# A change to a kernel

A Trainium2 kernel in Tile. Each change is traced through the code before it is run; then its result is given, and at the end why.

## The inputs

From the reference program:

~~~python
D_MODEL = 1024
BATCH = 1
SEQ = 2048
DEPTH = 1
CHUNK = 64
N_LEFT_CHUNKS = 8
A_HEADS = 8
A_HEAD_DIM = 64
A_WIDTH = A_HEADS * A_HEAD_DIM
REL_CLIP = 128
R_HEADS = 8
R_KEY_DIM = 64
R_VAL_DIM = 128
R_QK_WIDTH = R_HEADS * R_KEY_DIM
R_V_WIDTH = R_HEADS * R_VAL_DIM
ROPE_BASE = 10000.0
NORM_EPS = 1e-6
GN_EPS = 1e-5
NEG_INF = -1e30
IN_SPLITS = (A_WIDTH, A_WIDTH, A_WIDTH, A_WIDTH, R_QK_WIDTH, R_QK_WIDTH, R_V_WIDTH, R_V_WIDTH, D_MODEL, D_MODEL)
IN_WIDTH = 4 * A_WIDTH + 2 * R_QK_WIDTH + 2 * R_V_WIDTH + 2 * D_MODEL
kernel_name = "hybrid_chunk_attn_retention_gated"
_drawn_inputs = setup_inputs
def setup_inputs(seed: int = 0) -> dict:
    key = jax.random.key(seed)
    ks = jax.random.split(key, 10)
    x = jax.random.normal(ks[0], (BATCH, SEQ, D_MODEL), jnp.float32)
    norm_gain = 1.0 + 0.01 * jax.random.normal(ks[1], (DEPTH, D_MODEL), jnp.float32)
    w_in = jax.random.normal(ks[2], (DEPTH, D_MODEL, IN_WIDTH), jnp.float32) * D_MODEL ** -0.5
    rel_bias = 0.5 * jax.random.normal(ks[3], (DEPTH, A_HEADS, 2 * REL_CLIP + 1), jnp.float32)
    gn_gain = 1.0 + 0.01 * jax.random.normal(ks[4], (DEPTH, R_V_WIDTH), jnp.float32)
    w_out_attn = jax.random.normal(ks[5], (DEPTH, A_WIDTH, D_MODEL), jnp.float32) * A_WIDTH ** -0.5
    w_out_ret = jax.random.normal(ks[6], (DEPTH, R_V_WIDTH, D_MODEL), jnp.float32) * R_V_WIDTH ** -0.5
    w_out = jax.random.normal(ks[7], (DEPTH, D_MODEL, D_MODEL), jnp.float32) * D_MODEL ** -0.5
    final_gain = 1.0 + 0.01 * jax.random.normal(ks[8], (D_MODEL,), jnp.float32)
    return {"x": x, "norm_gain": norm_gain, "w_in": w_in, "rel_bias": rel_bias,
            "gn_gain": gn_gain, "w_out_attn": w_out_attn, "w_out_ret": w_out_ret,
            "w_out": w_out, "final_gain": final_gain}
def setup_inputs(seed=0):
    import zlib
    import numpy as np
    out = dict(_drawn_inputs(seed))
    spreads = {}
    factors = {'norm_gain': 7.951, 'rel_bias': 5.108, 'gn_gain': 8.0, 'final_gain': 5.996}
    for name, (base, spread) in spreads.items():
        noise = np.random.default_rng([zlib.crc32(name.encode()), seed]).standard_normal(out[name].shape)
        drawn = base * np.exp(spread * noise) if base else spread * noise
        out[name] = __import__('jax').numpy.asarray(drawn.astype(out[name].dtype))
    for name, factor in factors.items():
        out[name] = (out[name] * factor).astype(out[name].dtype)
    return out
~~~

## The kernel

This version passes the check below. Parts that the changes do not touch are left out, as marked.

~~~python
from collections import deque
from contextlib import ExitStack
import numpy as np
import concourse.bass as bass
import concourse.tile as tile
from concourse import mybir
from concourse._compat import with_exitstack
from concourse.masks import make_identity
F32 = mybir.dt.float32
F32R = mybir.dt.float32r
BF16 = mybir.dt.bfloat16
I32 = mybir.dt.int32
AF = mybir.ActivationFunctionType
ALU = mybir.AluOpType
AX = mybir.AxisListType
PSUM = bass.MemoryType.PSUM
DRAM = bass.MemoryType.DRAM
P = 128
SEQ = 2048
DM = 1024
CHUNK = 64
HEADS = 8
HD = 64
DV = 128
B = 512
NB = SEQ // B
T = 256
WIN = 640
ROPE_BASE = 10000.0
NORM_EPS = 1e-6
GN_EPS = 1e-5
MASK = 1e30
RSQRT_MAGIC = 1597463007.0
C_QA, C_KA, C_VA, C_GA = 0, 512, 1024, 1536
C_QR, C_KR, C_VR, C_GR = 2048, 2560, 3072, 4096
# ... lines 36 to 41 stand in the diff
SUMS = 3
LO_LAG = 4
CS = 6
E_PROJ = 23
E_ATT = 16
E_RET = 22
E_MRG = 23
PR_BUFS = 4
ATT_FILLS = (1.0, 1.0)
PV_LAG = 3
RET_FILLS = (2.1, 2.3)
ROT_LATE = 10
PUT = 6
RAW_LEADS = (9, 8)
TR_LATER = 16
YR_FROM = 14
YR_EVERY = 8
ONE = 31
@with_exitstack
def hybrid_kernel(
    ctx: ExitStack,
    tc: tile.TileContext,
    x: bass.AP,
    norm_gain: bass.AP,
    w_in: bass.AP,
    rel_rev: bass.AP,
    gn_gain: bass.AP,
    w_out_attn: bass.AP,
    w_out_ret: bass.AP,
    w_out: bass.AP,
    final_gain: bass.AP,
    rot_k: bass.AP,
    rot_q: bass.AP,
    dmask: bass.AP,
    kdecay: bass.AP,
    onehot: bass.AP,
    out: bass.AP,
):
    nc = tc.nc
    gammas = [1.0 - 2.0 ** (-5.0 - h) for h in range(HEADS)]
    const = ctx.enter_context(tc.tile_pool(name="const", bufs=1))
    res = ctx.enter_context(tc.tile_pool(name="res", bufs=1))
    wp = ctx.enter_context(tc.tile_pool(name="wp", bufs=1))
    small = ctx.enter_context(tc.tile_pool(name="small", bufs=4))
    ps_acc = ctx.enter_context(tc.tile_pool(name="ps_acc", bufs=4, space=PSUM))
    dram = ctx.enter_context(tc.tile_pool(name="dram", bufs=1, space=DRAM))
    phase = [None]
    epool, xpool = [None], [None]
    def r32(ap):
        return ap.bitcast(F32)
    def ACC(name):
        return ps_acc.tile([P, 512], F32, tag="acc", name=name)
    def C(name, dt=F32):
        return wp.tile([P, 512], dt, tag="c", bufs=CS, name=name)
    def E(name, dt=F32, shape=(P, 512)):
        return epool[0].tile(list(shape), dt, tag="e", name=name)
    def TR(name):
        return xpool[0].tile([P, 512], F32, tag="tr", name=name)
    def D(name, shape, dt=F32):
        return dram.tile(list(shape), dt, name=name)
    def open_phase(name, e_bufs, tr_bufs=0):
        st = ExitStack()
        phase[0] = st
        epool[0] = st.enter_context(tc.tile_pool(name=f"e_{name}", bufs=e_bufs, reuse_waits="tile"))
        if tr_bufs:
            xpool[0] = st.enter_context(
                tc.tile_pool(name=f"tr_{name}", bufs=tr_bufs, space=PSUM, reuse_waits="tile")
            )
        return st
# ... lines 111 to 123 left out
    dma = Ordered(nc.sync).dma_start
# ... lines 125 to 135 left out
    cscr = [D(f"cs_{m}", [4, P, B]) for m in range(7)]
# ... lines 137 to 156 left out
    def rsqrt(v, y, tmp, hv):
# ... lines 158 to 162 left out
        if v.shape[-1] == 1:
# ... lines 164 to 167 left out
        for _ in range(3):
            dve.tensor_tensor(tmp, y, hv, ALU.mult)
            dve.tensor_tensor(tmp, tmp, y, ALU.mult)
            dve.scalar_tensor_tensor(y, tmp, 1.5, y, ALU.add, ALU.mult)
    def split(dst_h, dst_l, src, eng=None):
        act.copy(dst_h, src)
        (eng or dve).tensor_tensor(dst_l, src, r32(dst_h), ALU.subtract)
    PRODUCTS = [(0, "b11", "x"), (4, "t2", "y"), (5, "t3", "v"), (1, "b21", "x"),
                (3, "t1", "z"), (2, "t4", "w"), (6, "b22", "z")]
    def to_parts(m, k, t, eng=None):
        split(R[m][0][:, k, :], R[m][1][:, k, :], t, eng)
    steps = [0]
    deferred = []
    order = [0]
    credit = [0.0]
    ahead = [0]
    limit = [1 << 30]
    hooks = {}
    def later(n, fn):
        order[0] += 1
        deferred.append((steps[0] + n, order[0], fn))
        deferred.sort(key=lambda e: e[:2])
    def put(lag, dst, src):
        later(lag, lambda: dma(dst, src))
    def soon(n, fn):
        later(n, fn) if ahead[0] else fn()
    def flush():
        while deferred:
            deferred.pop(0)[2]()
    class Chunk:
        def __init__(self, job, c):
            self.job, self.c = job, c
            self.raw, self.parts, self.b = None, {}, None
            self.ps, self.started, self.done, self.got = {}, set(), set(), {}
        def load(self, js=None):
            self.raw = self.raw or []
            for j in range(self.job.kh) if js is None else js:
                raw = wp.tile([P, 4, T], F32, tag="raw", bufs=RAWS, name=f"raw_{self.job.name}_{self.c}_{j}")
                (dma if self.job.resident else act.dma_start)(raw, self.job.stream(self.c, j))
                self.raw.append(raw)
        def half(self, j, c):
            if self.job.paired[self.c]:
                return self.raw[j].rearrange("p k (i h c) -> p k h i c", i=4, h=2)[:, :, c]
            return self.raw[j][:, :, c * P:(c + 1) * P]
        def shaped(self, t):
            return t.rearrange("p k (i c) -> p k i c", i=4) if self.job.paired[self.c] else t
        def make(self, key, src, eng):
            name = f"{self.job.name}_{self.c}_{key}"
            ws = [wp.tile([P, 4, P], F32R, tag="p", bufs=PARTS, name=f"w{i}_{name}") for i in "hl"]
            wh, wl = (self.shaped(w) for w in ws)
            act.copy(wh, src)
            soon(LO_LAG if strict[0] else 0, lambda: eng.tensor_tensor(wl, src, r32(wh), ALU.subtract))
            self.parts[key] = ws
        def matmuls(self, o, ws, rs, start, stop):
            for k in range(4):
                mm = lambda a, b, first, last: pe.matmul(
                    o, a[:, k, :], b[:, k, :], start=first, stop=last, skip_group_check=True
                )
                mm(ws[0], rs[0], start and k == 0, False)
                mm(ws[0], rs[1], False, False)
                mm(ws[1], rs[0], False, stop and k == 3)
                if k < 3:
                    yield
        def bank(self, name):
            if name not in self.ps:
                self.ps[name] = ACC(f"ps_{self.job.name}_{self.c}_{name}")
            return self.ps[name]
    SUMS_OF = (("t1", "b12", "b11"), ("t2", "b22", "t1"), ("t3", "b12", "b22"), ("t4", "b21", "t2"))
# ... lines 236 to 241 stand in the diff
        def sum(self, dst, one, two, ring=None):
            b = self.b
            if dst in b:
                return
            name = f"{dst}_{self.job.name}_{self.c}"
            t = wp.tile([P, 4, P], F32, tag="t", bufs=SUMS, name=name) if ring is None else \
                ring(name).rearrange("p (k c) -> p k c", k=4)
# ... lines 249 to 259 stand in the diff
                if s[0] == PRODUCTS[n][1]:
                    self.sum(*s)
            late = pool if n in self.job.lo_pool or self.c < self.job.front and n == 6 else dve
            self.make(n, self.b[PRODUCTS[n][1]], late)
        def product(self, n):
            job = self.job
            m, _, bank = PRODUCTS[n]
            o = self.bank(bank)
            first = bank not in self.started
            self.started.add(bank)
            yield from self.matmuls(o, self.parts.pop(n), R[m], first, True)
            name = f"{job.name}_{self.c}"
            ps, done = self.ps, self.done
            done.add(n)
            if n == 0:
                self.u2 = C(f"u2_{name}")
                act.copy(self.u2, ps["x"])
            elif n == 1:
                dve.tensor_tensor(self.u2, ps["y"], self.u2, ALU.add)
            elif n == 2:
                self.u3 = C(f"u3_{name}")
                dve.tensor_tensor(self.u3, ps["v"], self.u2, ALU.add)
            elif n == 3:
                job.epilogue(self.c, 0, 0, ps["x"], True)
            elif n == 6:
                dve.tensor_tensor(self.u2, ps["z"], self.u2, ALU.add)
                job.epilogue(self.c, 0, 1, self.u2, False)
            if n in (2, 4) and {2, 4} <= done:
                c22 = C(f"c22_{name}")
                dve.tensor_tensor(c22, ps["z"], self.u3, ALU.add)
                job.epilogue(self.c, 1, 1, c22, False)
            if n in (2, 4, 5) and {2, 4, 5} <= done:
                dve.tensor_tensor(self.u3, ps["w"], self.u3, ALU.add)
                job.epilogue(self.c, 1, 0, self.u3, False)
    class Plain(Chunk):
        def at(self, n):
            kh = self.job.kh
            return n // (2 * kh), n // kh % 2, n % kh
        def prepare(self, n):
            c, i, j = self.at(n)
            if i == 0:
                self.make((c, j), self.half(j, c), dve)
        def product(self, n):
            job = self.job
            c, i, j = self.at(n)
            ws = self.parts[c, j] if i == 0 else self.parts.pop((c, j))
            o = self.bank((c, i))
            yield from self.matmuls(o, ws, R[job.resident[i, j]], j == 0, j == job.kh - 1)
            if j == job.kh - 1:
                job.epilogue(self.c, i, c, o, self.got.pop((c, i)))
        def before(self, n):
            c, i, _ = self.at(n)
            self.got[c, i] = self.job.before(self.c, i, c)
    class Job:
        def __init__(self, name, n, stream, epilogue, lo_pool=(), kh=2, resident=None, before=None, front=0):
            self.name, self.kh, self.stream, self.epilogue = name, kh, stream, epilogue
            self.resident, self.lo_pool, self.before, self.front = resident, lo_pool, before, front
            self.paired = [False] * n
            self.when = 0 if not resident else 2 * (kh - 1)
            self.lead = 1 if not resident else kh
            self.chunks = [(Plain if resident else Strassen)(self, c) for c in range(n)]
# ... lines 321 to 331 stand in the diff
    seq = []
    def prime(n):
        while ready[0] < min(n, len(seq)):
            _, ch, k = seq[ready[0]]
            ch.prepare(k)
            ready[0] += 1
            if ahead[0] and strict[0] and ready[0] + 1 < len(seq):
                _, ch, k = seq[ready[0] + 1]
                if isinstance(ch, Strassen):
                    ch.sums(k)
    def dense(jobs):
        chunks = [ch for job in jobs for ch in job.chunks]
        following = dict(zip(chunks, chunks[1:]))
        starts = [k for k, (job, ch, n) in enumerate(seq) if isinstance(ch, Plain) and ch.at(n)[2] == 0]
        count, begins = {}, {}
        for at, (job, ch, n) in enumerate(seq):
# ... lines 348 to 353 stand in the diff
                ch2, js = sooner[at]
                if ch2.raw is None or js[0]:
                    len(ch2.raw or ()) == js[0] and ch2.load(js)
            if count[ch] == job.when + 1 and ch in following and following[ch].raw is None:
                following[ch].load()
            prime(at + ahead[0] + 1)
            while starts and starts[0] <= at + job.lead:
                _, ch2, n2 = seq[starts.pop(0)]
                ch2.before(n2)
            yield from ch.product(n)
            for fn in hooks.get((job.name, ch.c, n), ()):
                fn()
            yield
    def step():
        steps[0] += 1
        while deferred and deferred[0][0] <= steps[0]:
            deferred.pop(0)[2]()
        try:
            next(stream[0])
        except StopIteration:
            while deferred:
                deferred.pop(0)[2]()
            return False
        return True
    def fill(n):
        credit[0] += n
        while credit[0] >= 1.0 and steps[0] < limit[0] and step():
            credit[0] -= 1.0
        credit[0] = min(credit[0], 1.0)
    def run_to(n):
        while steps[0] < n and step():
            pass
    def deviation(ss, rs, y, tmp, v):
        dve.scalar_tensor_tensor(v, ss[:, :, 0], DM * NORM_EPS, ss[:, :, 1], ALU.add, ALU.add)
        dve.tensor_scalar(tmp.bitcast(I32), v.bitcast(I32), 1, None, ALU.logical_shift_right)
        dve.tensor_scalar(y.bitcast(I32), tmp.bitcast(I32), -1.0, RSQRT_MAGIC, ALU.mult, ALU.add)
        for n in range(3):
            dve.scalar_tensor_tensor(tmp, y, -0.5, v, ALU.mult, ALU.mult)
            dve.tensor_tensor(tmp, tmp, y, ALU.mult)
            dve.scalar_tensor_tensor(rs if n == 2 else y, tmp, 1.5, y, ALU.add, ALU.mult)
    def start_up():
        nc.scalar.dma_start(ng, norm_gain.rearrange("o (k p) -> p (o k)", p=P))
        act.mul(ng, ng, DM ** 0.5)
        ch = jobs[0].chunks[:2]
        xa, xb = ([[E(f"x{i}_{t}_{f}") for f in range(2)] for t in range(4)] for i in "ab")
        junks = [C(f"junk_{k}") for k in range(2)]
        raws = [wp.tile([P, 4, T], F32, tag="raw", bufs=RAWS, name=f"raw_f{n}") for n in range(3)]
        for c in jobs[0].chunks[:3]:
            c.raw = []
        left, right = slice(0, P), slice(P, T)
        ch[0].b = {"b11": raws[0][:, :, left], "b12": raws[0][:, :, right],
                   "b21": raws[1][:, :, left], "b22": raws[1][:, :, right]}
        ch[1].b = {"b11": raws[2][:, :, left], "b12": raws[2][:, :, right]}
        def rows(xs, tok, t):
            for f in range(2):
                dma(xs[t][f], x[0, tok + t * P:tok + (t + 1) * P, 512 * f:512 * f + 512])
        def quarter(c, key):
            j, h = int(key[1]) - 1, int(key[2]) - 1
            dma(ch[c].b[key], w_cols(w_in, jobs[0].cols[c], 2, j)[:, :, h * P:(h + 1) * P])
        ss = {i: small.tile([P, 4, 2], F32, tag="ss", bufs=2, name=f"ss_{i}") for i in "ab"}
        nn = {i: [small.tile([P, 4], F32, tag=f"n{v}", bufs=2, name=f"n{v}_{i}") for v in range(4)] for i in "ab"}
        def squares(xs, i, t, on_dve=False):
            for f in range(2):
                junk = junks[on_dve].bitcast(BF16)[:, 512 * f:512 * f + 512]
                if on_dve:
                    dve.tensor_tensor_reduce(
                        junk, xs[t][f], xs[t][f], 1.0, 0.0, ALU.mult, ALU.add, ss[i][:, t, f:f + 1]
                    )
                else:
                    act.activation(junk, xs[t][f], AF.Square, accum_out=ss[i][:, t, f:f + 1])
        def chain(i, t0, t1):
            deviation(ss[i][:, t0:t1], *(n[:, t0:t1] for n in nn[i]))
# ... lines 426 to 442 left out
        quarter(0, "b11")
        rows(xb, B, 0)
        rows(xb, B, 1)
        quarter(1, "b11")
        quarter(0, "b21")
# ... lines 448 to 480 left out
        for i in range(2):
            ch[1].b[f"b2{i + 1}"] = E(f"b2{i + 1}", shape=(P, 4, P))
        quarter(1, "b21")
        rows(xb, B, 3)
        for c in range(2):
            quarter(c, "b12")
            quarter(c, "b22")
# ... lines 488 to 502 left out
        for dst in (0, 1, 3):
            ch[0].sum(*SUMS_OF[dst])
# ... lines 505 to 526 left out
        for dst in (0, 1, 3):
            ch[1].sum(*SUMS_OF[dst], E)
# ... lines 529 to 545 left out
        for c in range(2):
            ch[c].sum(*SUMS_OF[2], E)
# ... lines 548 to 565 left out
    def second_half(at):
        ss = small.tile([P, 8, 2], F32, tag="ss8", bufs=1, name="ss8")
        rs = small.tile([P, 8], F32, tag="rs8", bufs=1, name="rs8")
        def norm(t):
            xs = [E(f"xn_{t}_{f}") for f in range(2)]
            for f in range(2):
                dma(xs[f], x[0, 2 * B + t * P:2 * B + (t + 1) * P, 512 * f:512 * f + 512])
            def squares(f):
                act.activation(xs[f], xs[f], AF.Square, accum_out=ss[:, t, f:f + 1])
            for f in range(2):
                later(10 + 3 * f, lambda f=f: squares(f))
        def chain():
            tiny = TR("tiny")
            y = tiny[:, 0:8]
            tmp, v = (small.tile([P, 8], F32, tag=f"{n}8", bufs=1, name=f"{n}8") for n in "tv")
            deviation(ss, rs, y, tmp, v)
        for t in range(8):
            later(at + 14 * t, lambda t=t: norm(t))
        later(at + 14 * 8 + 12, chain)
        def piece(k):
            tiles = {}
            def fetch(i, f):
                a = tiles[i, f] = E(f"xs_{k}_{i}_{f}", shape=(P, 4, P))
                rows = x[0, (2 + i) * B:(3 + i) * B, 512 * f + k * P:512 * f + (k + 1) * P]
                dma(a, rows.rearrange("(t p) c -> p t c", p=P))
                later(8, lambda: scale(i, f))
            def scale(i, f):
                a = tiles[i, f]
                for t in range(4):
                    later(t // 2, lambda t=t: act.mul(a[:, t], a[:, t], rs[:, 4 * i + t:4 * i + t + 1]))
                later(6, lambda: turn(i, f))
            def turn(i, f):
                a = tiles[i, f]
                ps = TR(f"pst_{k}_{i}_{f}")
                for t in range(4):
                    pe.transpose(ps[:, t * P:(t + 1) * P], a[:, t, :], ident)
                a = tiles[i, f] = a.rearrange("p t c -> p (t c)")
                later(1, lambda: act.activation(a, ps, AF.Copy, scale=ng[:, 4 * f + k:4 * f + k + 1]))
            def store(m, t, lag):
                put(lag + 4, cscr[m][k], t)
            def first():
                s1 = tiles["s1"] = E(f"s1_{k}")
                pool.tensor_tensor(s1, tiles[1, 0], tiles[1, 1], ALU.add)
                store(2, tiles[1, 1], 2)
                store(3, s1, 4)
            def second():
                a11 = tiles[0, 0]
                s2 = tiles["s2"] = E(f"s2_{k}")
                dve.tensor_tensor(s2, tiles["s1"], a11, ALU.subtract)
                dve.tensor_tensor(tiles[1, 0], tiles[1, 0], a11, ALU.subtract)
                store(0, a11, 2)
                store(4, s2, 4)
                store(5, tiles[1, 0], 4)
            def third():
                a12 = tiles[0, 1]
                s4 = E(f"s4_{k}")
                pool.tensor_tensor(s4, a12, tiles["s2"], ALU.subtract)
                store(1, a12, 2)
                store(6, s4, 4)
            fetch(1, 0)
            later(3, lambda: fetch(1, 1))
            later(6, lambda: fetch(0, 0))
            later(10, lambda: fetch(0, 1))
            later(24, first)
            later(28, second)
            later(32, third)
        for k in range(4):
            later(at + 14 * 8 + 18 + 44 * k, lambda k=k: piece(k))
    def refill(m, k, src, lag, low=None):
        wh, wl = R[m][0][:, k, :], R[m][1][:, k, :]
        dma(r32(wl), src)
# ... lines 637 to 646 stand in the diff
    def w_stream(w, cols, n=2):
        def stream(c, j):
            return w_cols(w, cols[c], n, j)
        return stream
    def turned(src, name):
        tr = TR(name)
        for t in range(4):
            pe.transpose(tr[:, t * P:(t + 1) * P], src[:, t * P:(t + 1) * P], ident)
        return tr
    def halves(t):
        return r32(t).rearrange("p (u n) -> p u n", u=2)
    def two(name, shape=(P, 512)):
        return [E(f"{n}_{name}", F32R, shape) for n in "hl"]
    def ep_qa(cc, b, j, src, ps):
        p = 2 * cc + j
        def go():
            qh, ql = two(f"qa_{b}_{p}")
            act.mul(qh, src, -0.125)
            def rest():
                dve.scalar_tensor_tensor(ql, src, -0.125, r32(qh), ALU.mult, ALU.subtract)
                put(PUT, r32(qascr[p][b][:, :, 0, :]), halves(qh))
                put(PUT, r32(qascr[p][b][:, :, 1, :]), halves(ql))
            soon(2, rest)
        go() if ps else soon(1, go)
    def ep_ka(cc, b, j, src, ps):
        p = 2 * cc + j
        def go():
            kh, kl = two(f"ka_{b}_{p}")
            act.copy(kh, src)
            def rest():
                dve.tensor_tensor(kl, src, r32(kh), ALU.subtract)
                for i in range(2):
                    put(PUT, r32(kascr[2 * p + i][b][0:64, :]), r32(kh[64 * i:64 * i + 64, :]))
                    put(PUT, r32(kascr[2 * p + i][b][64:128, :]), r32(kl[64 * i:64 * i + 64, :]))
            soon(2, rest)
        go() if ps else soon(1, go)
    def plain(src, ps, name):
        if not ps:
            return src
        t = E(name)
        act.copy(t, src)
        return t
    def ep_va(cc, b, j, src, ps):
        p = 2 * cc + j
        v = plain(src, ps, f"vat_{b}_{p}")
        def rest():
            tr = turned(v, f"trva_{b}_{p}")
            pv = tr.rearrange("p (t i d) -> p i t d", t=4, i=2)
            vt = [E(f"vat_{b}_{p}_{i}", F32R, (P, 4, P)) for i in range(2)]
            def high(i):
                act.copy(vt[i][:, :, 0:HD], pv[:, i])
            def low(i):
                dve.tensor_tensor(vt[i][:, :, HD:P], pv[:, i], r32(vt[i][:, :, 0:HD]), ALU.subtract)
                put(PUT, r32(vascr[2 * p + i][b]), r32(vt[i]).rearrange("p t c -> p (t c)"))
            for i in range(2):
                later(1 + i, lambda i=i: high(i))
                later(3 + i, lambda i=i: low(i))
        later(7, rest)
    tables = {}
    def load_tables(kind, cc, b):
        two_ = (rot_k[cc], kdecay[cc]) if kind == "k" else (rot_q[0, cc], rot_q[1, cc])
        tables[kind, cc, b] = [E(f"cs_{kind}_{cc}_{b}_{n}") for n in range(2)]
        for t, src in zip(tables[kind, cc, b], two_):
            dma(t, src[:, b * B:(b + 1) * B])
    firsts = {}
    def ep_rotated(kind):
        def epilogue(cc, b, j, src, ps):
            a = plain(src, ps, f"x{kind}_{cc}_{b}_{j}")
# ... lines 715 to 717 left out
            j0, a0 = firsts.pop((kind, cc, b))
            xs = [a, a0] if j0 else [a0, a]
            c, s = tables.pop((kind, cc, b))
# ... lines 721 to 735 left out
    def parted(xs, nm, at, eng, dst):
# ... lines 737 to 744 left out
        for n in range(2):
            later(at + n, lambda n=n: high(n))
            later(at + 4 + 2 * n, lambda n=n: low(n))
# ... lines 748 to 812 left out
    def projection(name, s, kinds, lo_pool=(), front=0):
        cols = [col + T * cc for col, _, cc in kinds]
        def epilogue(c, i, j, src, ps):
            kinds[c][1](kinds[c][2], 2 * s + i, j, src, ps)
        for c, (col, _, cc) in enumerate(kinds):
            if col in (C_KR, C_QR):
                kind = "k" if col == C_KR else "q"
                for n, i in ((4, 1), (5, 0)):
                    hooks[name, c, n] = [lambda a=(kind, cc, 2 * s + i): load_tables(*a)]
        job = Job(name, len(kinds), w_stream(w_in, cols), epilogue, lo_pool, front=front)
        job.cols = cols
        job.paired = [col in (C_KR, C_QR) for col, _, _ in kinds]
        return job
    QA, KA, VA, KR, QR, VR = (
# ... lines 827 to 830 left out
    QKV = [QA[0], KA[0], KR[0], VA[0], VR[0], QR[0], KA[1], VR[1], KR[1], QA[1], VR[2], QR[1], VA[1], VR[3]]
# ... lines 832 to 835 left out
    def fill_ya(s, i, m):
        for k in range(4):
            later(1 + k, lambda k=k: refill(m, k, oascr[k][2 * s + i], 8))
    def finish_yr(h, b, lead):
        a, u, r = (E(f"{n}_{h}_{b}") for n in ("yr", "yv", "rb"))
        dma(a, orscr[h // 2][b][h % 2])
        dma(u, urscr[h][b])
        dma(r, rsscr[b // 2][8 * b + h].rearrange("(o d) -> o d", o=1).broadcast_to([P, B]))
# ... lines 844 to 848 left out
        later(lead, gated)
        later(lead + 2, rest)
    def fill_yr(s, i, j, m):
        for k in range(4):
            later(1 + 2 * k, lambda k=k: refill(m, k, yrscr[4 * j + k][2 * s + i], 10))
    def before_ba(s):
        def load(c, i, j):
            d, b = 2 * c + j, 2 * s + i
            g = C(f"ga_{d}_{b}")
            dma(g, mascr[d][b])
            return g
        return load
# ... lines 861 to 865 left out
    def before_br(s):
        def load(c, i, j):
            d, b = 2 * c + j, 2 * s + i
            g, ta = C(f"gr_{d}_{b}"), C(f"ta_{d}_{b}")
            dma(g, mrscr[d][b])
            dma(ta, tascr[d][b])
            return g, ta
        return load
# ... lines 874 to 880 left out
    def fill_wo(i, j, m):
        def fetch(k):
            a = E(f"wo_{i}_{j}_{k}")
            row = (4 * j + k) * P
            dma(a, w_out[0, row:row + P, 512 * i:512 * i + 512])
# ... lines 886 to 893 left out
    def before_out(c, i, j):
        t = 2 * c + j
        xr, fg = E(f"xr_{t}_{i}"), E(f"fg_{t}_{i}")
        dma(xr, x[0, t * P:(t + 1) * P, 512 * i:512 * i + 512])
        dma(
# ... lines 899 to 921 left out
    def attention(s, sbp, ps_wide):
# ... lines 923 to 927 left out
        def load_k(h, b):
            kts[h, b] = E(f"ka_{h}_{b}", F32R)
            dma(r32(kts[h, b]), r32(kascr[h][b]))
        def load_v(h, b):
            vts[h, b] = E(f"va_{h}_{b}", F32R, (P, 4, P))
            dma(r32(vts[h, b]).rearrange("p t c -> p (t c)"), r32(vascr[h][b]))
        def load_q(h, b, un):
            q = E(f"qa_{h}_{b}_{un}", F32R, (P, 2, T))
            rows = qascr[h // 2][b][64 * (h % 2):64 * (h % 2) + 64, un]
            for half in range(2):
                dma(r32(q[64 * half:64 * half + 64]), r32(rows))
            qts[h, b, un] = q
        def load_u(h, b):
            uts[h, b] = E(f"ua_{h}_{b}")[0:64]
            dma(uts[h, b], uascr[h // 2][b][64 * (h % 2):64 * (h % 2) + 64])
        def load_bias(h):
            row = escr[h]
            bt = sbp.tile([P, WIN], F32, tag="bt", bufs=2, name=f"bt_{h}")
            dma(bt, bass.AP(tensor=row.tensor, offset=row.offset, ap=[[1, P], [1, WIN]]))
# ... lines 947 to 1055 left out
        for m in range(len(units) + 1):
# ... lines 1057 to 1079 left out
            if m:
                for _ in weighted(*units[m - 1], prs.pop(m - 1)):
                    fill(ATT_FILL)
        fill(PV_LAG + 2)
    def retention(s, ps_ret):
# ... lines 1085 to 1089 left out
        tiles, values, dms = {}, {}, {}
        begun = [False]
        def load_scored(p, st):
# ... lines 1093 to 1099 left out
            for n in range(2):
                dma(
# ... lines 1102 to 1104 left out
            for i in range(2):
                q = E(f"qr_{nm}_{i}", F32R, (P, 2, T))
                for half in range(2):
                    dma(
# ... lines 1109 to 1113 left out
        def load_valued(p, st):
# ... lines 1115 to 1117 left out
            dma(r32(kd), r32(kdscr[p][b][:, un]))
            vs = []
            for i in range(2):
                v = E(f"vr_{nm}_{i}", F32R, (P, 2, 2 * DV))
                dma(
# ... lines 1123 to 1126 left out
            if st == 4:
                dma(state.rearrange("p i c -> p (i c)"), stscr[p])
                sstk = epool[0].tile([P, 2, DV], F32R, tag="sstk", bufs=2, name=f"sstk_{p}_{st}")
                dma(r32(sstk).rearrange("p i c -> p (i c)"), r32(skscr[p]))
                sstks[p, 4] = sstk
        def load_masks(p):
            dms[p] = [E(f"dm_{p}_{i}") for i in range(2)]
            for i in range(2):
                dma(dms[p][i], dmask[2 * p + i])
# ... lines 1136 to 1192 left out
        def sure(here):
            while not here():
                deferred.pop(0)[2]()
# ... lines 1196 to 1225 left out
            def high(o2):
                got.append(E(f"o2h_{nm}", F32R))
                act.copy(got[0], o2)
                later(2, lambda: low(o2))
            def low(o2):
                got.append(E(f"o2l_{nm}", F32R))
                pool.tensor_tensor(got[1], o2, r32(got[0]), ALU.subtract)
            later(1, out_)
            def sums():
                sure(lambda: len(got) == 2)
                for i in range(2):
                    r = 8 * b + 2 * p + i
                    for n, t in enumerate(got):
                        pe.matmul(
                            ssq[:, un * T:(un + 1) * T], ohr[:, ONE - r:ONE - r + 32],
                            t[:, i * T:(i + 1) * T],
                            start=not begun[0], stop=(p == 3 and st == 4 * s + 3 and i == 1 and n == 1),
                            skip_group_check=True,
                        )
                        begun[0] = True
            return sums
        load_scored(*todo[0])
        load_valued(*todo[0])
        load_scored(*todo[1])
        pend = None
        items = [(p, st, i) for p, st in todo for i in range(2)]
        fill(10)
        parts = {items[0]: scores(*items[0])}
        fill(RET_FILL)
        parts[items[1]] = scores(*items[1])
        fill(RET_FILL * 2)
        for n, (p, st, i) in enumerate(items):
            m = n // 2
            if i == 0:
                ops = ps_ret.tile([P, 512], F32, tag="o", bufs=1, name=f"o_{p}_{st}")
                if st < 7:
                    update(p, st)
                if m + 1 < len(todo):
                    load_valued(*todo[m + 1])
            fill(RET_FILL)
            if i == 1 and pend:
                pend()
            output(p, st, i, parts.pop((p, st, i)), ops)
            if i == 1:
                pend = evacuate(p, st, ops)
            if n + 2 < len(items):
                parts[items[n + 2]] = scores(*items[n + 2])
            if i == 0 and m + 2 < len(todo):
                load_scored(*todo[m + 2])
            fill(RET_FILL)
        fill(9)
        pend()
        y, tmp, hv, var = (E(f"rt{n}")[0:32] for n in range(4))
        chain = [
            lambda: dve.tensor_scalar(var, ssq, 1.0 / DV, GN_EPS, ALU.mult, ALU.add),
            lambda: dve.tensor_scalar(tmp.bitcast(I32), var.bitcast(I32), 1, None, ALU.logical_shift_right),
            lambda: dve.tensor_scalar(y.bitcast(I32), tmp.bitcast(I32), -1.0, RSQRT_MAGIC, ALU.mult, ALU.add),
        ]
        for _ in range(3):
            chain += [
                lambda: dve.scalar_tensor_tensor(tmp, y, -0.5, var, ALU.mult, ALU.mult),
                lambda: dve.tensor_tensor(tmp, tmp, y, ALU.mult),
                lambda: dve.scalar_tensor_tensor(y, tmp, 1.5, y, ALU.add, ALU.mult),
            ]
        chain.append(lambda: dma(rsscr[s], y))
        for n, fn in enumerate(chain):
            later(1 + n, fn)
        fill(len(chain))
    st = open_phase("proj0", E_PROJ, 4)
# ... lines 1295 to 1301 stand in the diff
    RYR = {(0, 0): 5, (0, 1): 1, (1, 0): 3, (1, 1): 2}
    RWO = {(0, 0): 6, (0, 1): 0, (1, 0): 4, (1, 1): 5}
    for s in range(2):
        jobs.append(Job(f"ba{s}", 4, w_stream(w_out_attn, [T * c for c in range(4)], 1), ep_ba(s),
                        kh=1, resident=RYA, before=before_ba(s)))
        jobs.append(Job(f"br{s}", 4, w_stream(w_out_ret, [T * c for c in range(4)]), ep_br(s),
                        resident=RYR, before=before_br(s)))
    jobs.append(Job("out", 8, mx_stream, ep_out, resident=RWO, before=before_out))
    end, at = {}, 0
    for j in jobs:
        at += j.size
        end[j.name] = at
    def hook(name, c, n, fn):
        hooks.setdefault((name, c, n), []).append(fn)
    for n in range(7):
        hook("g0", 13, n, lambda n=n: reload(n))
    hook("g1", 13, 0, lambda: fill_ya(0, 0, 0))
    hook("g1", 13, 1, lambda: fill_ya(0, 1, 4))
    for n, (i, j) in enumerate(RYR):
        hook("g1", 13, 6, lambda i=i, j=j, n=n: later(14 * n, lambda: fill_yr(0, i, j, RYR[i, j])))
        hook("ba1", n, 0, lambda i=i, j=j: fill_yr(1, i, j, RYR[i, j]))
    for i in range(2):
        hook("br0", i, 2, lambda i=i: fill_ya(1, i, RYA[i, 0]))
        hook("br1", 1 + i, 0, lambda i=i: fill_wo(i, 1 - i, RWO[i, 1 - i]))
    hook("br1", 0, 0, lambda: fill_wo(0, 0, 6))
# ... lines 1327 to 1334 stand in the diff
        oh = E("oh", shape=(P, NOH))
        ext = E("ext", shape=(HEADS, 257))
        held = E("held", shape=(HEADS, 511))
        dma(oh, onehot[:, 0:NOH])
        dma(ext, rel_rev)
        dma(gn, gn_gain.rearrange("o (k p) -> p (o k)", p=P))
        dma(flip, onehot[:, NOH + 32:NOH + 32 + P])
        def rest():
            dve.tensor_copy(ohr, oh)
            dve.tensor_scalar(ext, ext, -1.0, None, ALU.mult)
            dve.tensor_copy(held, ext[:, 0:1].broadcast_to([HEADS, 511]))
            put(3, escr[:, 511:768], ext)
            put(3, escr[:, 0:511], held)
        later(10, rest)
    later(14, tables_)
    second_half(24)
    def heads(s):
        st = open_phase(f"att{s}", E_ATT)
        with tc.tile_pool(name=f"sbp{s}", bufs=1, reuse_waits="tile") as sbp:
            with tc.tile_pool(name=f"ps_wide{s}", bufs=1, space=PSUM, reuse_waits="tile") as ps_wide:
                attention(s, sbp, ps_wide)
                flush()
        st.close()
        st = open_phase(f"ret{s}", E_RET)
        with tc.tile_pool(name=f"ps_ret{s}", bufs=1, space=PSUM, reuse_waits="tile") as ps_ret:
            retention(s, ps_ret)
            flush()
        return st
    run_to(end["p0"] + TR_LATER + 4)
    flush()
    st.close()
    limit[0] = end["g0"] - 2
    st = heads(0)
    limit[0] = 1 << 30
# ... lines 1369 to 1374 stand in the diff
    run_to(end["p1"] + TR_LATER + 4)
    flush()
    st.close()
    st = heads(1)
    flush()
    st.close()
    strict[0] = False
    st = open_phase("mrg", E_MRG, 4)
    for n, (b, h) in enumerate((b, h) for b in range(2, 4) for h in range(HEADS)):
        later(YR_FROM + YR_EVERY * n, lambda h=h, b=b: finish_yr(h, b, 8))
    while step():
        pass
    st.close()
def _constants():
    half = HD // 2
    inv = np.power(np.float32(ROPE_BASE), -np.arange(half, dtype=np.float32) / np.float32(half))
    ang = (np.arange(SEQ, dtype=np.float32)[:, None] * inv.astype(np.float32)[None, :]).astype(np.float64)
    cos, sin = np.cos(ang).T, np.sin(ang).T
    lg = np.log1p(-np.exp2(-5.0 - np.arange(HEADS, dtype=np.float64)))
    i = np.arange(SEQ) % T
    gq = np.exp((i + 1.0)[None, :] * lg[:, None]) * HD ** -0.5
    gk = np.exp((T - 1.0 - i)[None, :] * lg[:, None])
    cos, sin = np.tile(cos, (4, 1)), np.tile(sin, (4, 1))
    gq, gk = (np.repeat(g.reshape(2, 4, 1, SEQ), half, axis=2).reshape(2, P, SEQ) for g in (gq, gk))
    rot_q = np.stack([cos * gq, sin * gq]).astype(np.float32)
    j, q = np.arange(T)[:, None], np.arange(T)[None, :]
    ex = (np.abs(q - j) - q + j - T)[None] * lg[:, None, None]
    dm = np.where((j // CHUNK <= q // CHUNK)[None], np.exp(ex), 0.0)
    dm = dm.reshape(HEADS, 2, P, T).transpose(0, 2, 1, 3).reshape(HEADS, P, 2 * T)
    n = 2 * ONE + 1
    oh = np.zeros((P, n + 32 + P), np.float32)
    oh[:, ONE] = 1.0
    for r in range(32):
        oh[r, n + r] = 1.0
        oh[32 + r, n + r] = 1.0
    oh[np.arange(P), n + 32 + P - 1 - np.arange(P)] = 1.0
    return {
        "rot_k": (cos * gk).astype(np.float32),
        "rot_q": rot_q,
        "dmask": dm.astype(np.float32),
        "kdecay": (sin * gk).astype(np.float32),
        "onehot": oh,
    }
_INS = ["x", "norm_gain", "w_in", "rel_rev", "gn_gain", "w_out_attn", "w_out_ret", "w_out",
        "final_gain", "rot_k", "rot_q", "dmask", "kdecay", "onehot"]
def kernel(**inputs):
    import concourse.bacc as bacc
    from concourse.bass_utils import run_bass_kernel_spmd
    given = {k: np.asarray(v) for k, v in inputs.items()}
    given["rel_rev"] = given.pop("rel_bias")[0, :, ::-1]
    given.update(_constants())
    nc = bacc.Bacc("TRN2", target_bir_lowering=False, num_devices=1)
    arrays, args = {}, []
    for name in _INS:
        a = np.ascontiguousarray(given[name])
        arrays[f"in_{name}_dram"] = a
        args.append(
            nc.dram_tensor(f"in_{name}_dram", a.shape, mybir.dt.from_np(a.dtype), kind="ExternalInput").ap()
        )
    args.append(nc.dram_tensor("out_0_dram", (1, SEQ, DM), F32, kind="ExternalOutput").ap())
    with tile.TileContext(nc) as tc:
        hybrid_kernel(tc, *args)
    r = run_bass_kernel_spmd(nc, [arrays], core_ids=[0])
    return r.results[0]["out_0_dram"]
~~~

## The check

Each version is built for the chip and then run in the instruction-level simulator with its race detector on. The run must end, and the outputs must be finite and agree with the reference within bounds. A version can fail by a data race, a semaphore race, a deadlock, NaN or inf, wrong values, a read of memory that it has not written, or a refusal by the build. The simulator fills memory that was never written with NaN and refuses most reads of bytes that still belong to an earlier tile. Tile gives a tile its slot at its first write; tiles of one tag take their slots in the order in which the code first writes them, while other ready work may be reordered; a deadlock over slots is found when the kernel is built.

## Change 1, to the kernel above

~~~diff
--- before.py
+++ after.py
@@ -36,6 +36,7 @@
 C_MA, C_MR = 5120, 6144
 ORDERS = {"p": (0, 4, 1, 2, 3, 5, 6), "g": (0, 1, 2, 4, 3, 5, 6)}
 FRONT = (0, 3, 5, 1, 2, 4, 6)
+ORDERS["f"] = FRONT
 AHEAD = 3
 PARTS = 8
 RAWS = 3
@@ -236,6 +237,9 @@
     SUM_AT = {
         "p": {0: ("t1", "t2"), 4: ("t3",), 3: ("t4",)},
         "g": {0: ("t1", "t2"), 2: ("t3",), 5: ("t4",)},
+        "f": {0: ("t1", "t2"), 5: ("t4",)},
+        "first": {0: ("t1",), 3: ("t2",), 5: ("t4",), 2: ("t3",)},
+        "second": {5: ("t1", "t2", "t4"), 2: ("t3",)},
         "loose": {0: ("t1", "t2", "t3"), 3: ("t4",)},
     }
     class Strassen(Chunk):
@@ -249,11 +253,14 @@
             b[dst] = self.shaped(t)
             pool.tensor_tensor(b[dst], b[one], b[two], ALU.subtract)
         def sums(self, n):
-            if self.b is None:
+            if self.b is None and self.raw:
                 self.b = {f"b{j + 1}{c + 1}": self.half(j, c) for j in range(2) for c in range(2)}
-            for s in SUMS_OF if self.c >= self.job.front else ():
+            if self.c < self.job.front and self.job.name == "p0":
+                return
+            for s in SUMS_OF:
                 if s[0] in SUM_AT[self.job.orders[self.c] if strict[0] else "loose"].get(n, ()):
-                    self.sum(*s)
+                    early = self.c >= self.job.front or self.c == 0 and s[0] != "t3"
+                    self.sum(*s, None if early else E)
         def prepare(self, n):
             self.sums(n)
             for s in SUMS_OF:
@@ -321,11 +328,14 @@
             per = range(4 * kh) if resident else ORDERS[name[0]]
             self.orders = [name[0]] * n
             if name == "g0":
-                self.orders[-1] = "p"
-            seq = [(c, k) for c in range(n) for k in (per if resident else ORDERS[self.orders[c]])]
+                self.orders[-1] = "f"
+            if name == "p1":
+                self.orders[:2] = "first", "second"
+            seq = [(c, k) for c in range(front, n) for k in (per if resident else ORDERS[self.orders[c]])]
             if front:
-                seq = [(c, n) for n in FRONT for c in range(front)]
-                seq += [(c, k) for c in range(front, n) for k in per]
+                seq[:0] = [(c, n) for n in FRONT for c in range(front)]
+                if name == "p1":
+                    seq[1], seq[2] = seq[2], seq[1]
             self.seq = [(self.chunks[c], n) for c, n in seq]
             self.size = 4 * len(self.seq)
     ready = [0]
@@ -348,6 +358,13 @@
             if isinstance(ch, Strassen):
                 begins.setdefault(ch, at)
         sooner = {at - lead: (ch, [j]) for ch, at in begins.items() for j, lead in enumerate(RAW_LEADS)}
+        one, two_, three = jobs[2].chunks[:3]
+        for ch in (one, two_, three):
+            for lead in RAW_LEADS:
+                sooner.pop(begins[ch] - lead)
+        two_.raw, three.raw = [], []
+        at = begins[one]
+        sooner[at - 9], sooner[at - 6] = (one, [0]), (one, [1])
         for at, (job, ch, n) in enumerate(seq):
             count[ch] = count.get(ch, 0) + 1
             if at in sooner:
@@ -637,10 +654,10 @@
         later(lag, lambda: act.copy(wh, r32(wl)))
         later(lag + 2, lambda: (low or dve).tensor_tensor(wl, r32(wl), r32(wh), ALU.subtract))
     def reload(n):
-        m, at = PRODUCTS[n][0], ORDERS["p"].index(n)
+        m, at = PRODUCTS[n][0], FRONT.index(n)
         for k in range(4):
             t = 4 * at + k
-            later(1, lambda k=k, t=t: refill(m, k, cscr[m][k], 7 + 4 * t // 3 - 4 * at, pool if t % 3 == 2 else dve))
+            later(1, lambda k=k, t=t: refill(m, k, cscr[m][k], 8 + 2 * t - 4 * at, pool if t % 3 == 2 else dve))
     def w_cols(w, col, n, j):
         rows = w.shape[1] // n
         return w[0, rows * j:rows * j + rows, col:col + T].rearrange("(k p) f -> p k f", p=P)
@@ -1295,7 +1312,7 @@
     jobs = [
         projection("p0", 0, QKV, front=2),
         projection("g0", 0, GATES, (2, 5)),
-        projection("p1", 1, QKV),
+        projection("p1", 1, QKV, front=2),
         projection("g1", 1, GATES, (2, 5)),
     ]
     RYA = {(0, 0): 0, (1, 0): 4}
@@ -1327,8 +1344,9 @@
     hook("br1", 3, 4, lambda: fill_wo(1, 1, 5))
     stream = [dense(jobs)]
     seq.extend((job, ch, n) for job in jobs for ch, n in job.seq)
-    hook("p0", 0, 2, lambda: jobs[0].chunks[2].load([0]))
-    hook("p0", 1, 2, lambda: jobs[0].chunks[2].load([1]))
+    for j in (jobs[0], jobs[2]):
+        for i in range(2):
+            hook(j.name, i, 1 if j is jobs[2] else 2, lambda j=j, i=i: j.chunks[2].load([i]))
     start_up()
     ahead[0] = AHEAD
     def tables_():
@@ -1369,6 +1387,12 @@
     flush()
     st.close()
     st = open_phase("proj1", E_PROJ, 4)
+    ch = jobs[2].chunks[1]
+    ch.b = {}
+    for key in ("b11", "b12", "b21", "b22"):
+        ch.b[key] = E(f"{key}_p1", shape=(P, 4, P))
+        j, h = int(key[1]) - 1, int(key[2]) - 1
+        dma(ch.b[key], w_cols(w_in, jobs[2].cols[1], 2, j)[:, :, h * P:(h + 1) * P])
     run_to(end["g0"])
     for n, (b, h) in enumerate((b, h) for b in range(2) for h in range(HEADS)):
         later(10 + 20 * n, lambda h=h, b=b: finish_yr(h, b, 18))
~~~

### Trace

1. The diff, in its order.
 - `ORDERS["f"] = FRONT`: adds product order (0,3,5,1,2,4,6).
 - `SUM_AT`: adds "f", "first" and "second".
 - `sums`: builds `self.b` only when `raw` is non-empty, returns early for p0's front chunks, and chooses tag "t" or an `E` tile as the ring.
 - `Job`: g0's last chunk takes "f", p1's first two take "first" and "second". p1's sequence interleaves chunks 0 and 1, with entries 1 and 2 swapped.
 - `dense`: p1's raw loads move. Chunk 0 loads at begin-9 and begin-6; `two_.raw, three.raw = [], []`.
 - `reload`: the resident refill order becomes FRONT and its lags become 8+2t-4at.
 - `front=2` for p1; hooks load chunk 2 after p1 product 1 of chunks 0 and 1.
 - proj1 opening: four `E` tiles for chunk 1's quarters, loaded by DMA.

2. p1's sequence. The FRONT interleave is (0,0),(1,0),(0,3),(1,3),(0,5),(1,5),(0,1),(1,1),(0,2),(1,2),(0,4),(1,4),(0,6),(1,6), as (chunk,n). After the swap of 1 and 2 it is (0,0),(0,3),(1,0),(1,3),(0,5),(1,5),(0,1),(1,1),(0,2),(1,2),(0,4),(1,4),(0,6),(1,6). The length stays 14, so `size` and `end` are unchanged.

3. Operands needed per product: 0 b11, 3 t1, 5 t3, 1 b21, 2 t4, 4 t2, 6 b22. Sums: t1=b12-b11, t2=b22-t1, t3=b12-b22, t4=b21-t2. `prepare` calls `self.sums(n)`, then makes any sum equal to PRODUCTS[n][1] that is missing, so a late schedule entry is covered by the loop `if s[0] == PRODUCTS[n][1]: self.sum(*s)`. t4 needs t2.
 - "first": at 0 t1, at 3 t2, at 5 t4 and (fallback) t3. t2 exists before t4. At 2, t3 is already in `b` and returns.
 - "second": at 0 none; at 3 the fallback makes t1; at 5 t1 (returns), t2, t4, then t3.
 - "f": at 0 t1 and t2; at 3 t1 exists; at 5 t4, then t3 by fallback; the rest exist.
 All dependencies are met for every order.

4. Does look-ahead `sums` meet an unset `b`? `prime` calls `ch.sums(k)` on `seq[ready+1]` under `ahead` and `strict`. For p1 chunk 0 that may come before its raws are loaded. With AHEAD=3, `prime(at+4)` prepares index at+3 and looks at index at+4 (after the increment, `ready[0]+1` is at+5). So chunk 0, begin index G, is looked at when at = G-5. Its loads are at G-9 and G-6, both already issued, and `half` needs both raw tiles: `self.raw[j]` for j=0,1. They are present. The `sooner[at - 6]` test `len(ch2.raw or ()) == js[0]` is 1 == 1, so it loads.

5. Chunk 1 of p1: entries at G+2. Look-ahead reaches it at trip G-3. `two_.raw = []` makes the new guard `self.b is None and self.raw` false, so `b` stays None unless set. The quarters are set after `open_phase("proj1")`, before `run_to(end["g0"])`. Which step has been reached then? `limit[0] = end["g0"] - 2` during heads(0), each step is one yield. A product yields three times in `matmuls` (k<3) and once after, so four steps per entry; `end["g0"]` is 4G. Steps up to 4G-2 lie within entry G-1.

6. Thus by the limit the entry G-1 may already be running, and its `prime(G-1+4)` has prepared index G+2, which is (1,0). Its `prepare(0)` needs `self.b["b11"]` while `b` is None. Can that happen before proj1 opens? If heads(0) reaches the limit 4G-2, then entry G-1, whose first step is 4(G-1)+1, has begun. Then `self.make(n, self.b[...])` raises a TypeError. This must be checked against `fill`: `steps[0] < limit[0]`, so heads(0) stops at 4G-2 only if enough fills exist. `_fills` constants ATT_FILLS[0]=1.0 and RET_FILLS[0]=2.1 and the left-out `fill` calls decide.

7. Count the budget. p0 has 14 chunks of 7 products: 98 entries, 392 steps. g0: hook ("g0", 13, n) is on chunk 13 while GATES is left out; the old lines `self.orders[-1]` and the hook fit 14 chunks, or 392 steps less the 20 steps of `run_to(end["p0"]+20)`. So heads(0) must consume 370 steps to reach 4G-2. Retention: `todo` for s=0 has 4 pairs × 4 st = 16, hence 32 items, with two `fill(RET_FILL)` each: 64×2.1 = 134, plus 10+2.1+4.2+9+13 ≈ 38, in all ≈173. Attention: one `fill(1.0)` per yield of `weighted`, plus others; the yields are left out. Units: 8 heads × 4 (T=256 units, half the sequence) = 32, which need about 6 fills each to give 197. That is plausible, so the position at proj1 is near the limit but not printed.

8. Does `prime` use `ahead[0]` only at the entry's start? In `dense` the call `prime(at + ahead[0] + 1)` runs on the first `next` of the entry. At steps 4G-3 and beyond entry G-1 is started. In the former code, chunk 1's raws were loaded through `sooner`, so this question was new. If heads(0) ended at 4G-4 or lower, chunk 1's `b` is set in time. If it is beyond, `self.b[PRODUCTS[n][1]]` on None stops at trace time; that is a Python error, not a chip fault.

9. The limit constant says the author expects fills to run up to near g0's end. The limit of end-2 exists so that p1's epilogue does not begin early; it need not bind. `run_to(end["g0"])` after opening also covers leftovers. The deciding counts of `weighted` are left out, so the question stays open on the printed lines. A `sums` look-ahead with `b` None also matters: `self.sum` uses `b = self.b; if dst in b`. For chunk 1 "second" at n=0 has no sums, so None is not touched. That guarded arrangement, with `if self.b is None and self.raw`, shows the look-ahead was weighed: index G+2 looked at in trip G-3 happens inside heads(0), index prepared in G-1.

10. `E` sums for chunk 1: `early` is false for c=1, so t1..t4 go to `E` by `ring(name)`, reshaped "(k c)". Chunk 0's t3 also goes to `E`. These occur at n=5: chunk 0 (0,5) is index G+4, prepared at trip G+1, looked at in trip G-1. `sums` at 5 for "first" makes only t4, tag "t"; t3 falls in `prepare` at G+1, after proj1 opens. Chunk 1's t1 by fallback is at index G+3, prepared in trip G, also after opening. Hence no `E` tile is taken from retention's pool.

11. Tag "t" with SUMS=3: chunk 0 takes t1, t2, t4, all three slots. t1's make is at G+1, t2's at G+10, t4's at G+8. Chunk 2's t1, t2 at index G+14 looked at in trip G+9 need two free slots of tag "t". The t2 slot is released at chunk 0 product 4, index G+10, prepared in trip G+7, before trip G+9. No cycle appears.

12. Tag "raw", RAWS=3: chunk 0 holds two. g0's last chunk holds two. Chunk 0's j=0 load at G-9 takes the free third; j=1 at G-6 takes g0 chunk 13's first raw slot. In order "f" chunk 13 begins at G-7: b11 (0) at prep G-10, t1,t2 then t4 and t3 at index G-5 (prepared G-8), b21 at G-4 (prepared G-7), b22 at G-1 (prepared G-4). raw0 (b11,b12) is last read by t3 at trip G-8, before G-6. Then chunk 2's two loads come after (0,1) and (1,1), taking chunk 13's raw1 (read by trip G-4) and chunk 0's raw0 (t3, trip G+1). The first is the third slot in rotation; all are free.

13. Loads also come from `following[ch].raw is None`: `[]` is not None, so chunks 1 and 2 are not loaded twice. Hooks load chunk 2 with [0] after (0,1) at G+6 and [1] after (1,1) at G+7. Look-ahead at chunk 2, index G+14, is at G+9. Both are present.

14. PSUM "acc", bufs=4, with two interleaved chunks: x and y of p0's front use the same interleave, but p0 starts (0,0),(1,0),(0,3). In p1 the banks go x,z(0),x,z(1),v(0),v(1). Chunk 0's fifth bank v needs x free: x takes products 0 and 1, and 1 comes at G+6, after v. But the epilogue and bank names show x for 0 (b11) and 1 (b21); in FRONT product 3 uses z, and 5 uses v. Correcting by PRODUCTS index: n=0 x, n=1 y, n=2 v, n=3 is (1,"b21","x"), n=4 z, n=5 w, n=6 z.

15. So with n as index into PRODUCTS, step 3's operands are 0 b11, 1 t2, 2 t3, 3 b21, 4 t1, 5 t4, 6 b22. The redo: "first" t1 at 0, t2 at 3, t4 at 5, t3 at 2, none later than needed, with t4 after t2. "second": at 5 t1,t2,t4; at 2 t3. "f": t3 comes by fallback at 2. All met. Banks: x0,x1, w0,w1 at n=5, then y at n=1 after x freed by epilogue at n=3. n=5 finishes w only at {2,4,5}, so w0,w1 stay; y0,y1 replace x0,x1; v0,v1 replace y0,y1; z0,z1 replace v. Four banks suffice, the same for "f".

16. Rerun of raw and t. Chunk 13 reads raw0 last for t3 at index G-3 (prepared G-6), before the `sooner` load? At trip G-6 the load precedes `prime` in `dense`. The load of raw j=1 is issued on the sync queue and its slot waits for t3's pool read, which has no need of that load; in-order DMA waits finish. Chunk 0's t3 goes to `E` at trip G+5; chunk 2's second load at G+7 follows. Chunk 0's tag "t" slots: t2 is used at n=1 (prepared G+3), t4 at n=5, t1 at n=4 (prepared G+7), before G+9. All `E` sums fall at trip G+1's look at (1,5), index G+5 looked at in trip G: after opening.

17. `reload` in FRONT order: R[m] is refilled after its last g0 product n; chunk 13 now runs in FRONT, so the hook order matches. m's p1 use is at 2·at past G, and lag 8+2t-4at = 8+4at+2k grows within the distance 28+4at; "low" ends near 11+4at+6, below 24+4at. The swap moves (0,3) from G+2 to G+1: at=1, refill at ≤21 steps after product G-6, needed 28 steps later. Closed.

18. Forecast: orders, slots, banks and refills close by count. The riskiest access is chunk 1's `self.b["b11"]` at trip G-1, which closes only if heads(0) leaves steps at or below 4G-4; that count lies in left-out lines. The fact that `run_to(end["g0"])` follows the new `ch.b` lines suggests the tail of g0 runs there. A pass is likelier.

Verdict before the run: it passes the check (chance of passing: 66 in 100).

### Result

The version passed the check.

## Why change 1 passed

A near version deadlocked:

~~~text
DeadlockException: Deadlock detected!
Tile t3_g0_13_9002 (needed by I-9003, InstTensorTensor from kernel.py::118) is waiting for a slot of tag 't' of pool 'wp' (bufs=3); all of that tag's slots are held by t1_g0_13_8820, t2_g0_13_8822, t4_g0_13_8911.
If the tiles on a line above must be live at the same time, raise bufs= for their tag or give some of them another tag.
  line 1459, in kernel: with tile.TileContext(nc) as tc:
~~~

From that version to this one:

~~~diff
--- before.py
+++ after.py
@@ -238,5 +238,5 @@
         "p": {0: ("t1", "t2"), 4: ("t3",), 3: ("t4",)},
         "g": {0: ("t1", "t2"), 2: ("t3",), 5: ("t4",)},
-        "f": {0: ("t1", "t2"), 5: ("t4",), 2: ("t3",)},
+        "f": {0: ("t1", "t2"), 5: ("t4",)},
         "first": {0: ("t1",), 3: ("t2",), 5: ("t4",), 2: ("t3",)},
         "second": {5: ("t1", "t2", "t4"), 2: ("t3",)},
~~~

The easiest break is g0's last chunk. Order "f" runs products 0, 3, 5, 1, 2, 4, 6, whose operands are b11, b21, t4, t2, t3, t1, b22. Its front is 0, so all four sums use tag "t" with `SUMS = 3`; t1, t2 and t4 fill it, and t1 is needed until product 4.

With G as p1's first entry, t4 is prepared in trip G-8. `soon(LO_LAG if strict[0] else 0, ...)` defers its low part four steps, to trip G-7. t2 is prepared in G-7 and its low part issued at the start of G-6.

`"f": {0: ("t1", "t2"), 5: ("t4",)}` lists no t3, so only the fallback in `prepare` makes it, in G-6, after every reader of t4 and t2. Slots are then free.

The near version added `2: ("t3",)`. The look-ahead `ch.sums(k)` then made t3 in trip G-8, before t4's low part and t2's parts were issued. Its message shows the state: t3_g0_13 waiting while t1, t2 and t4 of g0_13 hold the three slots. Likely t4's low part, on Pool because of `(2, 5)`, stood behind the waiting t3, and t2's part tiles behind it by first-write order of tag "p". The message names the waiting tile and the holders, not this chain. One rule in it, slots taken in the code's first-write order, is Tile's.

On a chip. No chip run of this version is shown, and a pass in the simulator leaves that open.

The trace in hindsight. Step 18 forecast a pass, but no step counted tag "t" for g0's last chunk, the near version's fault.

False:
- Step 3, "3 t1, 5 t3, 1 b21, 2 t4, 4 t2": 3 b21, 5 t4, 1 t2, 2 t3, 4 t1 (step 15 corrects).
- Step 4, "looks at index at+4": at+5.
- Step 10, "t3 falls in `prepare` at G+1": look-ahead, G+3; step 16's "trip G+5" also errs. "Chunk 1's t1 by fallback is at index G+3": the look-ahead at index G+5 makes it, in trip G.
- Step 11, "t1's make is at G+1, t2's at G+10, t4's at G+8": G+7, G+3, G+1. "The t2 slot is released at chunk 0 product 4": product 1 reads t2, product 4 reads t1 (step 16 corrects).
- Step 12, "b21 at G-4": G-6; "t3 at trip G-8": G-6; "t3, trip G+1": G+3.
- Step 14's z and v banks: corrected.
- Step 16, "All `E` sums": t3 comes later, at G+3 and G+4. "issued on the sync queue": p1 has no `resident`, so `load` uses `act.dma_start`.

Steps 7 and 9 rested on left-out lines. The pass shows heads(0) stopped by 4G-4.

To carry over. When a product order or look-ahead table changes, count the sum tag's slots at each look-ahead write, and where all are held check that every read of at least one of the tiles holding them, the deferred low-part read and any sum included, has been issued before it.
